# A change to a kernel

A Trainium2 kernel in Tile for eight cores. Each change is traced through the code before it is run; then its result is given, and at the end why.

## The inputs

From the reference program:

~~~python
D_MODEL = 1024
BATCH = 1
SEQ = 1024
DEPTH = 1
HEAD_DIM = 64
RWKV_HEADS = 8
RWKV_WIDTH = RWKV_HEADS * HEAD_DIM
ATT_HEADS = 8
ATT_WIDTH = ATT_HEADS * HEAD_DIM
IDX_HEADS = 8
IDX_DIM = 64
DECAY_RANK = 64
AAA_RANK = 64
GATE_RANK = 128
MAX_TOPK = 256
Q_BLOCK = 128
ROPE_THETA = 10000.0
D_FF = ((8 * D_MODEL // 3 + 255) // 256) * 256
NORM_EPS = 1e-6
LNX_EPS = 64e-5
RWKV_COLS = 3 * RWKV_WIDTH + DECAY_RANK + AAA_RANK + GATE_RANK
ATT_COLS = 3 * ATT_WIDTH
IDX_COLS = IDX_HEADS * IDX_DIM + IDX_DIM + IDX_HEADS
GATE_COLS = 2 * D_MODEL
IN_COLS = RWKV_COLS + ATT_COLS + IDX_COLS + GATE_COLS
kernel_name = "hybrid_rwkv7_dsa_gated_block"
_drawn_inputs = setup_float32
def setup_float32(seed: int = 0) -> dict:
    key = jax.random.key(0)
    ks = jax.random.split(key, 24)
    nrm = lambda k, shape, s: jax.random.normal(k, shape, jnp.float32) * s
    return {
        "x": jax.random.normal(ks[0], (BATCH, SEQ, D_MODEL), jnp.float32),
        "norm1_g": 1.0 + nrm(ks[1], (D_MODEL,), 0.05),
        "w_in": nrm(ks[2], (D_MODEL, IN_COLS), D_MODEL ** -0.5),
        "tshift_mu": jax.random.uniform(ks[3], (RWKV_COLS,), jnp.float32),
        "w_decay_up": nrm(ks[4], (DECAY_RANK, RWKV_WIDTH), 0.5 * DECAY_RANK ** -0.5),
        "w0": nrm(ks[5], (RWKV_WIDTH,), 0.5),
        "a_up": nrm(ks[6], (AAA_RANK, RWKV_WIDTH), 0.5 * AAA_RANK ** -0.5),
        "a0": nrm(ks[7], (RWKV_WIDTH,), 0.5),
        "g_up": nrm(ks[8], (GATE_RANK, RWKV_WIDTH), GATE_RANK ** -0.5),
        "k_k": 0.85 + nrm(ks[9], (RWKV_WIDTH,), 0.05),
        "k_a": 1.0 + nrm(ks[10], (RWKV_WIDTH,), 0.05),
        "r_k": nrm(ks[11], (RWKV_HEADS, HEAD_DIM), 0.1),
        "lnx_g": 1.0 + nrm(ks[12], (RWKV_WIDTH,), 0.05),
        "lnx_b": nrm(ks[13], (RWKV_WIDTH,), 0.01),
        "w_o_rwkv": nrm(ks[14], (RWKV_WIDTH, D_MODEL), RWKV_WIDTH ** -0.5),
        "w_o_att": nrm(ks[15], (ATT_WIDTH, D_MODEL), ATT_WIDTH ** -0.5),
        "w_out": nrm(ks[16], (D_MODEL, D_MODEL), D_MODEL ** -0.5),
        "norm2_g": 1.0 + nrm(ks[17], (D_MODEL,), 0.05),
        "w_ffn_in": nrm(ks[18], (D_MODEL, 2 * D_FF), D_MODEL ** -0.5),
        "w_ffn_out": nrm(ks[19], (D_FF, D_MODEL), D_FF ** -0.5),
        "normf_g": 1.0 + nrm(ks[20], (D_MODEL,), 0.05),
    }
def setup_float32(seed=0):
    import zlib
    import numpy as np
    out = dict(_drawn_inputs(seed))
    spreads = {}
    factors = {'w_decay_up': 2.862, 'k_k': 50.771, 'k_a': 2.728, 'lnx_g': 3.531, 'lnx_b': 25.071}
    for name, (base, spread) in spreads.items():
        noise = np.random.default_rng([zlib.crc32(name.encode()), seed]).standard_normal(out[name].shape)
        drawn = base * np.exp(spread * noise) if base else spread * noise
        out[name] = __import__('jax').numpy.asarray(drawn.astype(out[name].dtype))
    for name, factor in factors.items():
        out[name] = (out[name] * factor).astype(out[name].dtype)
    return out
def setup_inputs():
    return {k: jnp.asarray(v).astype(jnp.bfloat16) for k, v in setup_float32(0).items()}
~~~

## The kernel

This version passes the check below. Parts that the changes do not touch are left out, as marked.

~~~python
import numpy as np
import ml_dtypes
from concourse import mybir
import concourse.bass as bass
from concourse.kernels.custom_comms import mesh
BF = mybir.dt.bfloat16
F32 = mybir.dt.float32
AF = mybir.ActivationFunctionType
OP = mybir.AluOpType
AX = mybir.AxisListType
_ALL = ("core_a", "core_b", "hbm")
_GROUPS = [list(range(8))]
NEG = -1e30
TOPK = 256
N_BISECT = 12
NCHUNK = 8
NFI0 = 4
START_A = 12
START_B = 1
START_G = 30
OFF_A = 1
C_DECAY = float(np.exp(-0.5))
def input_shard_spec():
    return {
        "w_decay_up": (None, _ALL),
        "a_up": (None, _ALL),
        "g_up": (None, _ALL),
        "w0": (_ALL,),
        "a0": (_ALL,),
        "k_k": (_ALL,),
        "k_a": (_ALL,),
        "r_k": (_ALL, None),
        "lnx_g": (_ALL,),
        "lnx_b": (_ALL,),
    }
def _bf(a):
    return np.ascontiguousarray(np.asarray(a, np.float32).astype(ml_dtypes.bfloat16))
def _tables():
    i = np.arange(128)
    same = (i[:, None] // 64) == (i[None, :] // 64)
    ident = np.eye(128)
    incl = same & (i[:, None] <= i[None, :])
    excl = same & (i[:, None] < i[None, :])
    suf = same & (i[:, None] > i[None, :])
    lev = []
    for b in (1, 2, 4, 8, 16, 32):
        t, s = i[None, :], i[:, None]
        lev.append(((t // b) % 2 == 1) & (s // b == t // b - 1))
    m1 = lev[0].T
    cols = [ident, incl, excl, suf, excl, incl, excl, incl, m1] + lev
    idenths = np.concatenate([np.eye(64), np.eye(64)], axis=0)
    idsel = np.zeros((128, 128))
    idsel[:64, :64] = np.eye(64)
    idsel[64:, 64:] = np.eye(64)
    blk2 = np.zeros((128, 2))
    blk2[:64, 0] = 1
    blk2[64:, 1] = 1
    sel8 = np.zeros((128, 512))
    for n in range(8):
        sel8[n, n * 64:(n + 1) * 64] = 1
    cbf = np.concatenate([np.asarray(c, np.float32) for c in cols] + [idenths, idsel, blk2, sel8], axis=1)
    inv = 1.0 / (10000.0 ** (np.arange(32, dtype=np.float32) * 2.0 / 64))
    ang = np.arange(1024, dtype=np.float32)[:, None] * inv[None, :]
    cs = np.concatenate([np.cos(ang), np.sin(ang)], axis=1).astype(np.float32)
    ropek = cs.reshape(8, 128, 64).transpose(1, 0, 2)
    m = np.arange(1920)
    cb = np.where(m[None, :] - 896 <= i[:, None], 0.0, NEG)
    key = np.arange(1024)
    tie = np.stack([-(key // 256) * 256 * 2.0 ** -100, -(key % 256) * 2.0 ** -100])
    flag = np.where(np.arange(1024) < TOPK, -1e29, 0.0).astype(np.float32)
    rown = np.concatenate([cs * 0.125, flag[:, None]], axis=1).astype(np.float32)
    small = np.tile(np.arange(1, 9, dtype=np.float32)[None, :], (128, 1))
    return _bf(cbf), _bf(ropek), _bf(cb), _bf(tie), rown, small
def kernel(tc, ins, outs):
    nc = tc.nc
    V, S, G, T = nc.vector, nc.scalar, nc.gpsimd, nc.tensor
    out = outs[0]
    SYNC = mybir.DependencyInfo(mybir.DependencyClass.Sync, mybir.DependencyReason.DATA)
    t_cbf, t_ropek, t_cb, t_tie, t_rown, t_small = _tables()
    d_id = nc.inline_tensor(np.ascontiguousarray(t_cbf[:, 0:128]), name="c_id")
    d_cbf = nc.inline_tensor(np.ascontiguousarray(t_cbf[:, 128:]), name="c_cbf")
    d_ropek = nc.inline_tensor(t_ropek, name="c_ropek")
    d_cb = nc.inline_tensor(t_cb, name="c_cb")
    d_tie = nc.inline_tensor(t_tie, name="c_tie")
    d_rown = nc.inline_tensor(t_rown, name="c_rown")
    d_small = nc.inline_tensor(t_small, name="c_small")
    w_in = ins["w_in"]
    from contextlib import ExitStack
    with ExitStack() as es:
        cp = es.enter_context(tc.sbuf_pool(name="cst", bufs=1))
        wst = es.enter_context(tc.sbuf_pool(name="wst", bufs=NCHUNK))
        pp = es.enter_context(tc.psum_pool(name="ps", bufs=1))
        wb_es, wa_es = ExitStack(), ExitStack()
        wb = wb_es.enter_context(tc.sbuf_pool(name="wb", bufs=1))
        wa = wa_es.enter_context(tc.sbuf_pool(name="wa", bufs=1, side="right"))
        pools = {"a": wa, "b": wb}
        NB = {"a": 3, "b": 4, "c": 1}
        def psf(t="a"):
            return pp.tile([128, 512], F32, name="psf", tag=t, bufs=NB[t])
        def psh(t="a"):
            return pp.tile([128, 1024], BF, name="psh", tag=t, bufs=NB[t])
        def sbp(which):
            def f(shape, dt, name, tag=None, bufs=None):
                return pools[which].tile(shape, dt, name=name, tag=tag or name, **({} if bufs is None else {"bufs": bufs}))
            return f
        sb = sbp("b")
        def cst(shape, dt, name, tag=None):
            return cp.tile(shape, dt, name=name, tag=tag or name)
# ... lines 109 to 121 left out
        for i in range(1, 8):
            dma(out=xs[i][:], in_=ins["x"][0, 128 * i:128 * i + 128, :])
        wer = cst([128, 8, 520], BF, "wer")
        wwd, wrk, wwi = wer[:, :, 0:256], wer[:, :, 256:448], wer[:, :, 448:520]
        dma(out=wwd, in_=w_in[:, 1536:1792].rearrange("(k p) n -> p k n", p=128))
        dma(out=wwi, in_=w_in[:, 3840:3912].rearrange("(k p) n -> p k n", p=128))
        big = []
        def bigdma(out, in_):
            i = dma(out=out, in_=in_)
            if len(big) >= 2:
                tc.add_manual_dep(i.ins, big[-2].ins.name, SYNC, reason="pace")
            big.append(i)
            return i
        def wchunk():
            return wst.tile([128, 8, 512], BF, name="wch", tag="w")
        def wcols(c0):
            t = wchunk()
            src = w_in[:, c0:c0 + 512].rearrange("(k p) n -> p k n", p=128)
            for i in range(2):
                bigdma(t[:, 4 * i:4 * i + 4, :], src[:, 4 * i:4 * i + 4, :])
            return t
# ... lines 143 to 153 left out
        dma(out=prw[8:10, :], in_=mu[1536:1792].rearrange("(k p) -> k p", p=128))
        wkv = cst([128, 8, 128], BF, "wkv")
        for q in range(2):
            dma(out=wkv[:, :, q * 64:64 + q * 64],
                in_=w_in[:, bass.ds(pid * 64 + 2304 + 512 * q, 64)].rearrange("(k p) n -> p k n", p=128))
        wup = cst([65, 64], BF, "wup")
# ... lines 160 to 167 left out
        bigdma(cb[:], d_cb[:, bass.ds(896 - pid * 128, 1024)])
        ropek = cst([128, 8, 64], BF, "ropek")
        dma(out=ropek[:], in_=d_ropek[:, :, :])
        lng = cst([128, 2, 64], BF, "lng")
        dma(out=lng[:, 0, :], in_=ins["lnx_g"][:].partition_broadcast(128))
# ... lines 173 to 176 left out
        dma(out=tie[:], in_=d_tie[:, :])
        w_q = wcols(1792)
        w_g = [wcols(3912 + 512 * i) for i in range(4)]
        as4 = lambda t: t[:].rearrange("p a b -> p (a b)").rearrange("p (k n) -> p k n", k=4)
# ... lines 181 to 196 left out
        def load_fi(i, t=None):
            t = t if t is not None else wchunk()
            for u in range(2):
                bigdma(t[:, :, 256 * u:256 * (u + 1)],
                       ins["w_ffn_in"][:, 2816 * u + 256 * i:2816 * u + 256 * (i + 1)].rearrange("(k p) n -> p k n", p=128))
            w_fi.append(t)
# ... lines 203 to 218 left out
        def pow_rsqrt(dst, src):
            n = src.shape[1]
            G.tensor_tensor(dst, src, nh[:, 0:n], OP.pow)
        def mean_rstd(src, name):
            ssq = cst([128, 2], F32, name + "s")
            jk = sb([128, 1024], BF, "junk")
            S.activation(jk[:, 0:512], src[:, 0:512], AF.Square, accum_out=ssq[:, 0:1])
            S.activation(jk[:, 512:1024], src[:, 512:1024], AF.Square, accum_out=ssq[:, 1:2])
            ms = cst([128, 1], F32, name + "m")
            V.scalar_tensor_tensor(ms[:], ssq[:, 0:1], 1.0, ssq[:, 1:2], OP.mult, OP.add)
            V.tensor_scalar(ms[:], ms[:], 1.0 / 1024, 1e-6, OP.mult, OP.add)
            rs = cst([128, 1], F32, name + "r")
            pow_rsqrt(rs[:], ms[:])
            return rs
        def gather(dst, src, pattern="R p f -> S p R f", kind="repeat"):
            with tc.collective(replica_groups=_GROUPS, shared_outs=[dst], sems=1) as cc:
                (recv,) = cc.sems
                inc = cc.remote_dma_broadcast_einops(dst, src, remote_sem=recv, **{kind: pattern})
                cc.wait_inc(recv, inc, acquire=[dst])
        ssq = [cst([128, 1], F32, "ssq%d" % i) for i in range(9)]
        rs_ = [cst([128, 1], F32, "rs%d" % i) for i in range(9)]
        def norm_rows(x, i):
            jk = sa([128, 1024], BF, "junk", tag=("thwd", "shw")[i % 2])
            if i in (4,):
                V.scalar_tensor_tensor(jk[:], x, 1.0, x, OP.mult, OP.mult, accum_out=ssq[i][:])
            else:
                S.activation(jk[:], x, AF.Square, accum_out=ssq[i][:])
            V.tensor_scalar(ssq[i][:], ssq[i][:], 1.0 / 1024, 1e-6, OP.mult, OP.add)
            pow_rsqrt(rs_[i][:], ssq[i][:])
# ... lines 248 to 259 left out
        for k in range(5, 8):
            S.activation(uo[:, k, :], pts[:, k * 128:(k + 1) * 128], AF.Copy, scale=gcol[:, k:k + 1])
        uT = cst([128, 8, 8, 128], BF, "uT")
        def norm_half(h):
            for i in range(4 * h, 4 * h + 4):
# ... lines 265 to 271 left out
            for k in range(8):
                src = pt[k // 2][:, (k % 2) * 512:(k % 2) * 512 + 512].rearrange("p (r t) -> p r t", r=4)
                d = uT[:, 4 * h:4 * h + 4, k, :]
                if k % 2 == 1:
                    S.activation(d, src, AF.Copy, scale=gcol[:, k:k + 1])
# ... lines 277 to 284 left out
        for k in range(8):
            T.matmul(p[:, 256:328], uo[:, k, :], wwi[:, k, :], start=(k == 0), stop=(k == 7))
        S.copy(pl[:, 0:2, :].rearrange("p a t -> p (a t)"), p[:, 0:256])
        wix = cst([128, 8], F32, "wix")
        V.tensor_copy(wix[:], p[:, 320:328])
# ... lines 290 to 294 left out
        V.tensor_tensor(kt_[3][:], p[:, 288:320], rown[:, 0:32], OP.mult)
        V.tensor_tensor(ki[:, 0, :], kt_[0][:], kt_[1][:], OP.subtract)
        V.tensor_tensor(ki[:, 1, :], kt_[2][:], kt_[3][:], OP.add)
        p = psh()
        T.transpose(p[0:64, 0:128], ki[:].rearrange("p a b -> p (a b)"), ident)
        V.tensor_copy(pl[0:64, 2, :], p[0:64, 0:128])
        pg = sb([128, 8, 3, 128], BF, "pg")
        gather(pg[:].rearrange("p r a t -> p r (a t)"), pl[:].rearrange("p a t -> p (a t)"))
        norm_half(0)
        norm_half(1)
# ... lines 305 to 319 left out
        V.tensor_scalar(rkc[:], blk2, pc[:, 8:9], None, OP.mult)
        def own_proj(w, width=512):
            p = psf("b")
            for k in range(8):
                T.matmul(p[:, 0:width], uo[:, k, :], w[:, k, 0:width], start=(k == 0), stop=(k == 7))
            return p
        cosq = rown[:, 0:32].unsqueeze(1).to_broadcast([128, 8, 32])
        sinq = rown[:, 32:64].unsqueeze(1).to_broadcast([128, 8, 32])
        def rope_q(p, name, tag=None):
            v4_ = p[:].rearrange("p (h two d) -> p h two d", h=8, two=2)
            x1, x2 = v4_[:, :, 0, :], v4_[:, :, 1, :]
            r = sb([128, 8, 2, 32], BF, name, tag)
            t = [sb([128, 8, 32], F32, "rpq%d" % i) for i in range(4)]
            V.tensor_tensor(t[0][:], x1, cosq, OP.mult)
            V.tensor_tensor(t[1][:], x2, sinq, OP.mult)
            V.tensor_tensor(t[2][:], x1, sinq, OP.mult)
            V.tensor_tensor(t[3][:], x2, cosq, OP.mult)
            G.tensor_tensor(r[:, :, 0, :], t[0][:], t[1][:], OP.subtract)
            G.tensor_tensor(r[:, :, 1, :], t[2][:], t[3][:], OP.add)
            return r
        def head_t(src, name):
            dst = sb([64, 8, 128], BF, name)
            p = psh("b")
            for h in range(8):
                T.transpose(p[0:64, h * 128:(h + 1) * 128], src[:, h, :, :].rearrange("p a b -> p (a b)"), ident)
            S.copy(dst[:].rearrange("p h t -> p (h t)"), p[0:64, :])
            return dst
        def gen_rwkv():
# ... lines 348 to 350 left out
            def proj(q):
                p = psf()
                for k in range(8):
                    for h in range(2):
                        T.matmul(p[64 * h:64 * h + 64, :].rearrange("p (r t) -> p r t", r=4), wrk[:, k, q * 64:(q + 1) * 64],
                                 uT[:, 4 * h:4 * h + 4, k, :], start=(k == 0), stop=(k == 7))
                t1 = sb([128, 512], BF, "t1r", bufs=2)
                S.activation(t1[:], p[:], AF.Copy, scale=om[:, q:q + 1])
                prev = sb([128, 1], F32, "prev%d" % q)
                V.memset(prev[:], 0.0)
                S.copy(prev[64:128, :], p[0:64, 511:512])
                d = sb([128, 512], BF, "rkv%d" % q)
                V.scalar_tensor_tensor(d[:, 1:512], p[:, 0:511], pc[:, q:q + 1], t1[:, 1:512], OP.mult, OP.add)
                V.scalar_tensor_tensor(d[:, 0:1], prev[:], pc[:, q:q + 1], t1[:, 0:1], OP.mult, OP.add)
                rkv[q] = d
            def shift(g, dst):
                t1 = sb([128, 8, 128], BF, "t1w", tag="t1w%d" % g)
                src = pg[:, :, g, :]
                muc = pc[:, 6 + g:7 + g]
                V.tensor_scalar(t1[:], src, om[:, 6 + g:7 + g], None, OP.mult)
                V.scalar_tensor_tensor(dst[:, :, 1:128], src[:, :, 0:127], muc, t1[:, :, 1:128], OP.mult, OP.add)
                V.scalar_tensor_tensor(dst[:, 1:8, 0:1], src[:, 0:7, 127:128], muc, t1[:, 1:8, 0:1], OP.mult, OP.add)
                V.tensor_copy(dst[:, 0, 0:1], t1[:, 0, 0:1])
# ... lines 374 to 384 left out
            pss = psf()
            for n4 in range(4):
                T.matmul(pss[:, 2 * n4:2 * n4 + 2], sq[:, n4 * 128:(n4 + 1) * 128], blk2, start=True, stop=True)
            rn = sb([128, 8], F32, "rn")
            V.tensor_scalar(rn[:], pss[:, 0:8], 1e-24, None, OP.max)
# ... lines 390 to 405 left out
            for i, nm, sc in ((1, "Pe", -C_DECAY), (0, "Pi", C_DECAY), (0, "P", -C_DECAY), (2, "Ps", -C_DECAY)):
                if nm != "P":
                    pl_ = psf()
                    for n4 in range(4):
                        for h in range(2):
                            n = h * 4 + n4
                            T.matmul(pl_[64 * h:64 * h + 64, n4 * 128:(n4 + 1) * 128], gtok[:, n * 64:(n + 1) * 64],
                                     tri[:, i * 128:(i + 1) * 128], start=True, stop=True)
                yield
# ... lines 415 to 432 left out
            prn = psf()
            for n4 in range(4):
                for h in range(2):
                    cn = 2 * n4 + h
                    T.matmul(prn[64 * h:64 * h + 64, n4 * 128:(n4 + 1) * 128], sel8[:, cn * 64:(cn + 1) * 64], rnT[:],
                             start=True, stop=True)
            kkn = sb([128, 512], BF, "kkn")
# ... lines 440 to 446 left out
            AR = sb([128, 4, 2, 128], BF, "AR")
            v4 = lambda t: t[:].rearrange("p (n t) -> p n t", n=4)
            be = sb([128, 512], BF, "be")
# ... lines 450 to 459 left out
            XT = sb([128, 8, 128], BF, "XT")
            Tm = [sb([128, 8, 128], BF, "Tm%d" % i) for i in range(2)]
            TT = [sb([128, 8, 128], BF, "TT%d" % i) for i in range(2)]
# ... lines 463 to 465 left out
            def hs(n):
                return slice(64 * (n // 4), 64 * (n // 4) + 64)
            def cs(n):
                return slice((n % 4) * 128, (n % 4 + 1) * 128)
# ... lines 470 to 489 left out
            def amask(l):
                for g in range(2):
                    gs = slice(4 * g, 4 * g + 4)
                    (G if l > 1 else V).tensor_tensor(AmT[l][:, gs, :], XT[:, gs, :], b4(lev[l]), OP.mult)
            for l in range(1, 4):
                amask(l)
            GR = sb([128, 8, 384], BF, "GR")
            for n in range(8):
# ... lines 498 to 502 left out
                if n % 2 == 0:
                    S.copy(GR[:, n, :], p[:, 0:384])
                    G.tensor_tensor(GR[:, n, :], GR[:, n, :], m_r3, OP.mult)
                else:
                    V.tensor_tensor(GR[:, n, :], p[:, 0:384], m_r3, OP.mult)
            cur = 0
            for l in range(1, 6):
                am = AmT[l]
                nxt = 1 - cur
                Q = [sb([128, 4, 128], BF, "Qs%d" % g, bufs=2) for g in range(2)]
                for g in range(2):
# ... lines 514 to 516 left out
                    yield
                    (S.copy if g == 0 else V.tensor_copy)(Q[g][:].rearrange("p a b -> p (a b)"), pq[:])
                for g in range(2):
                    gs = slice(4 * g, 4 * g + 4)
# ... lines 521 to 532 left out
                    yield
                    S.copy(TT[nxt][:, gs, :].rearrange("p a b -> p (a b)"), p2[:])
                if l < 3:
                    amask(l + 3)
# ... lines 537 to 548 left out
            VT = sb([128, 4, 128], BF, "VT", tag="exPe")
            BST = sb([128, 4, 128], BF, "BST", tag="exPi")
            KST = sb([128, 4, 128], BF, "KST", tag="qm")
            RHS = sb([128, 8, 2, 64], BF, "RHS", tag="mk1")
            pA, pB = psh(), psh()
            for n4 in range(4):
                c = slice(n4 * 128, (n4 + 1) * 128)
                c2 = slice(512 + n4 * 128, 640 + n4 * 128)
                T.transpose(pA[:, c], v_s[:, c], ident)
                T.transpose(pA[:, c2], AR[:, n4, 0, :], ident)
                T.transpose(pB[:, c], bs[:, c], ident)
                T.transpose(pB[:, c2], ks[:, c], ident)
            yield
            S.copy(VT[:].rearrange("p n c -> p (n c)"), pA[:, 0:512])
            for h in range(2):
                S.copy(RHS[:, 4 * h:4 * h + 4, 0, :], pA[:, 512:1024].rearrange("p (n c) -> p n c", n=4)[:, :, 64 * h:64 * h + 64])
            S.copy(BST[:].rearrange("p n c -> p (n c)"), pB[:, 0:512])
            S.copy(KST[:].rearrange("p n c -> p (n c)"), pB[:, 512:1024])
            def vt(n):
                return VT[:, n % 4, 64 * (n // 4):64 * (n // 4) + 64]
# ... lines 569 to 586 left out
            gs_ = sb([128, 8, 64], BF, "gs_", tag="be")
            S.copy(gs_[:].rearrange("p n c -> p (n c)"), pgt[:])
            pbn = psf()
            for n4 in range(4):
                T.matmul(pbn[:, 2 * n4:2 * n4 + 2], rkm[:, n4 * 128:(n4 + 1) * 128], rkc[:], start=True, stop=True)
            yield
            bon = sb([128, 8], F32, "bon")
# ... lines 594 to 601 left out
            WU = sb([128, 8, 128], BF, "WU", tag="shw")
            for g in range(2):
# ... lines 604 to 607 left out
                yield
                (S.copy if g else V.tensor_copy)(WU[:, 4 * g:4 * g + 4, :].rearrange("p a b -> p (a b)"), p[:])
            yield
            MT = sb([64, 16, 64], BF, "MT", tag="thwd")
            NN = [sb([64, 8, 64], BF, "NN%d" % g, tag="Tm%d" % g) for g in range(2)]
            RT = sb([64, 8, 128], BF, "RT", tag="t1w0")
            YL = sb([128, 8, 64], F32, "YL", tag="sgd")
            for g in range(2):
                hb = slice(64 * g, 64 * g + 64)
                for e in range(2):
# ... lines 618 to 624 left out
                        T.matmul(pmn[0:64, cm], WU[eb, n, 0:64], BST[eb, i, hb], start=True, stop=False)
                        T.matmul(pmn[0:64, cm], idsel[g], dpc[:, c8, :], start=False, stop=True)
                        T.matmul(pmn[0:64, cn], BST[eb, i, hb], WU[eb, n, 64:128], start=True, stop=False)
                        T.matmul(pmn[0:64, cn], KST[eb, i, hb], VT[eb, i, hb], start=False, stop=True)
                    yield
                    mtv = MT[:].rearrange("p (n e) c -> p n e c", e=2)[:, 4 * g:4 * g + 4, e, :]
                    nnv = NN[g][:].rearrange("p (n e) c -> p n e c", e=2)[:, :, e, :]
                    S.copy(mtv, pmn[0:64, 0:256].rearrange("p (n c) -> p n c", n=4))
                    V.tensor_copy(nnv, pmn[0:64, 256:512].rearrange("p (n c) -> p n c", n=4))
            yield
            St = sb([64, 16, 64], BF, "St", tag="t1w1")
            V.memset(St[:, 0, :], 0.0)
            V.tensor_copy(St[:, 1, :], NN[0][:, 0, :])
            for c in range(1, 15):
                p = psf()
                T.matmul(p[0:64, 0:64], ident[0:64, 0:64], NN[c // 8][:, c % 8, :], start=True, stop=False)
                T.matmul(p[0:64, 0:64], MT[:, c, :], St[:, c, :], start=False, stop=True)
                yield
                S.copy(St[:, c + 1, :], p[0:64, 0:64])
            for g in range(2):
                prt = psf()
                for i in range(4):
                    n = 4 * g + i
                    cc = slice(i * 128, (i + 1) * 128)
                    T.matmul(prt[0:64, cc], WU[:, n, 0:64], GR[:, n, 0:128], start=True, stop=False)
                    T.matmul(prt[0:64, cc], idsel[g], AR[:, i, 1, :], start=False, stop=True)
                yield
                S.copy(RT[:, 4 * g:4 * g + 4, :].rearrange("p a b -> p (a b)"), prt[0:64, :])
            pyl = psf()
            for n in range(8):
                cc = slice(n * 64, (n + 1) * 64)
                T.matmul(pyl[:, cc], GR[:, n, 0:128], WU[:, n, 64:128], start=True, stop=False)
                T.matmul(pyl[:, cc], GR[:, n, 256:384], vt(n), start=False, stop=True)
            yield
            S.copy(YL[:].rearrange("p n c -> p (n c)"), pyl[:])
            ysend = sb([128, 8, 64], BF, "ysend", tag="rkv0")
            for g in range(2):
                gs = slice(4 * g, 4 * g + 4)
                py = psf()
                for i in range(4):
                    n = 4 * g + i
                    for e in range(2):
                        T.matmul(py[64 * e:64 * e + 64, i * 64:(i + 1) * 64], RT[:, n, 64 * e:64 * e + 64], St[:, 2 * n + e, :],
                                 start=True, stop=True)
                yield
                yv = sb([128, 4, 64], F32, "yv", tag="t1r", bufs=2)
                V.tensor_tensor(yv[:], py[:, 0:256].rearrange("p (n c) -> p n c", n=4), YL[:, gs, :], OP.add)
                ysq = sb([128, 4, 64], F32, "ysq", tag="Qs0", bufs=2)
                S.activation(ysq[:], yv[:], AF.Square)
                sm = sb([128, 4], F32, "sm", bufs=2)
                V.tensor_reduce(sm[:], yv[:], AX.X, OP.add)
                yield
                mean = sb([128, 4], F32, "mean", bufs=2)
                V.tensor_scalar(mean[:], sm[:], 1.0 / 64, None, OP.mult)
                m2 = sb([128, 4], F32, "m2", bufs=2)
                V.tensor_tensor(m2[:], mean[:], mean[:], OP.mult)
                sqs = sb([128, 4], F32, "sqs", bufs=2)
                V.tensor_reduce(sqs[:], ysq[:], AX.X, OP.add)
                yield
                var = sb([128, 4], F32, "var", bufs=2)
                V.scalar_tensor_tensor(var[:], sqs[:], 1.0 / 64, m2[:], OP.mult, OP.subtract)
                V.tensor_scalar(var[:], var[:], 0.0, 64e-5, OP.max, OP.add)
                rstd = sb([128, 4], F32, "rstd", bufs=2)
                pow_rsqrt(rstd[:], var[:])
                yield
                yc = sb([128, 4, 64], F32, "yc", tag="Qs1", bufs=2)
                V.tensor_tensor(yc[:], yv[:], mean[:].unsqueeze(2).to_broadcast([128, 4, 64]), OP.subtract)
                V.tensor_tensor(yc[:], yc[:], gl[:, gs, :], OP.mult)
                V.tensor_tensor(yc[:], yc[:], rstd[:].unsqueeze(2).to_broadcast([128, 4, 64]), OP.mult)
                V.tensor_tensor(ysend[:, gs, :], yc[:], h2[:, gs, :], OP.add)
            gather(yrecv[:], ysend[:], "R P S F -> S P R F", "rearrange")
        def gen_att():
            qi = rope_q(own_proj(w_qi), "qi")
            awx = cst([128, 8], F32, "awx")
            S.activation(awx[:], wix[:], AF.Abs)
            sgx = cst([128, 8], F32, "sgx")
            S.activation(sgx[:], wix[:], AF.Sign)
            qiT = head_t(qi, "qiT")
            yield
            dsg = sb([128, 8, 128], BF, "dsg")
            for h in range(0, 8, 2):
                V.tensor_scalar(dsg[:, h, :], ident, sgx[:, h:h + 1], None, OP.mult)
            Bm2 = sb([128, 2], F32, "Bm2")
            sco = sb([128, 1024], F32, "sco")
            s16 = sb([128, 1024], BF, "s16")
            for hf in range(2):
                sc_ = psf("c")
                prevs = None
                for h in range(9):
                    if h < 8:
                        use_act = h % 2 == 0
                        p = psf("b")
                        T.matmul(p[:].rearrange("p (r t) -> p r t", r=4), qiT[:, h, :], pg[0:64, 4 * hf:4 * hf + 4, 2, :], start=True, stop=True)
                        sr = sb([128, 512], BF, "sr", tag="rpq%d" % (h % 4))
                        if use_act:
                            S.activation(sr[:], p[:], AF.Relu, scale=awx[:, h:h + 1])
                        else:
                            V.tensor_scalar(sr[:], p[:], 0.0, wix[:, h:h + 1], OP.max, OP.mult)
                    if prevs is not None:
                        T.matmul(sc_[:], prevs[0], prevs[1], start=(h == 1), stop=False)
                    prevs = (dsg[:, h, :] if use_act else ident, sr[:])
                    yield
                T.matmul(sc_[:], ones[0:2, :], tie[:, 512 * hf:512 * hf + 512], start=False, stop=True)
                V.tensor_reduce(Bm2[:, hf:hf + 1], sc_[:], AX.X, OP.max, apply_absolute_value=True)
                V.tensor_tensor(sco[:, 512 * hf:512 * hf + 512], sc_[:], cb[:, 512 * hf:512 * hf + 512], OP.add)
                S.copy(s16[:, 512 * hf:512 * hf + 512], sco[:, 512 * hf:512 * hf + 512])
                yield
            yield
            kvs = sb([128, 8, 64], BF, "kvs", tag="qiT")
            vsend = sb([128, 8, 64], BF, "vsend")
            for n4 in range(2):
                p = psf("b")
                for i in range(4):
                    for k in range(8):
                        T.matmul(p[:, i * 128:(i + 1) * 128], uT[:, 4 * n4 + i, k, :], wkv[:, k, :], start=(k == 0), stop=(k == 7))
                yield
                pv = p[:].rearrange("p (i c) -> p i c", i=4)
                S.copy(kvs[:, 4 * n4:4 * n4 + 4, :], pv[:, :, 0:64])
                S.copy(vsend[:, 4 * n4:4 * n4 + 4, :], pv[:, :, 64:128])
            kvr = sb([128, 8, 2, 32], BF, "kvr")
            kv5 = kvs[:].rearrange("p n (two d) -> p n two d", two=2)
            cosk, sink = ropek[:, :, 0:32], ropek[:, :, 32:64]
            tk4 = sb([128, 4, 8, 32], BF, "tk4", tag="dsg")
            tk = [tk4[:, i] for i in range(4)]
            G.tensor_tensor(tk[0], kv5[:, :, 0, :], cosk, OP.mult)
            G.tensor_tensor(tk[1], kv5[:, :, 1, :], sink, OP.mult)
            G.tensor_tensor(tk[2], kv5[:, :, 0, :], sink, OP.mult)
            G.tensor_tensor(tk[3], kv5[:, :, 1, :], cosk, OP.mult)
            G.tensor_tensor(kvr[:, :, 0, :], tk[0], tk[1], OP.subtract)
            G.tensor_tensor(kvr[:, :, 1, :], tk[2], tk[3], OP.add)
            kT = head_t(kvr, "kT")
            karr = cst([64, 8, 1024], BF, "karr", tag="uT")
            gather(karr[:], kT[:].rearrange("p n t -> p (n t)"))
            varr = cst([128, 8, 512], BF, "varr", tag="wer")
            gather(varr[:], vsend[:].rearrange("p n t -> p (n t)"))
            yield
            q_ = rope_q(own_proj(w_q), "qq", "qi")
            qT = head_t(q_, "qT")
            yield
            wc = sb([128, N_BISECT + 1], F32, "wc")
            V.tensor_tensor(wc[:, 0:1], Bm2[:, 0:1], Bm2[:, 1:2], OP.max)
            V.tensor_scalar(wc[:, 0:1], wc[:, 0:1], 1.001, 1e-20, OP.mult, OP.add)
            for i in range(N_BISECT):
                V.tensor_scalar(wc[:, i + 1:i + 2], wc[:, i:i + 1], 0.5, None, OP.mult)
            mid = sb([128, 1], F32, "mid", bufs=2)
            V.memset(mid[:], 0.0)
            gej = sb([128, 1024], BF, "gej", tag="ge")
            for i in range(N_BISECT):
                cnt = sb([128, 1], F32, "cnt", bufs=2)
                V.tensor_scalar(gej[:], s16[:], mid[:], None, OP.is_ge, OP.add, accum_out=cnt[:])
                sg = sb([128, 1], F32, "sg", bufs=2)
                V.tensor_scalar(sg[:], cnt[:], float(TOPK), -0.5, OP.is_ge, OP.add)
                md2 = sb([128, 1], F32, "mid", bufs=2)
                V.scalar_tensor_tensor(md2[:], sg[:], wc[:, i:i + 1], mid[:], OP.mult, OP.add)
                mid = md2
                if i % 2:
                    yield
            lo = sb([128, 1], F32, "lo")
            V.tensor_tensor(lo[:], mid[:], wc[:, N_BISECT:N_BISECT + 1], OP.subtract)
            hi = sb([128, 1], F32, "hi")
            V.tensor_tensor(hi[:], mid[:], wc[:, N_BISECT:N_BISECT + 1], OP.add)
            chi = sb([128, 1], F32, "chi")
            ge = sb([128, 1024], F32, "ge")
            V.tensor_scalar(ge[:], s16[:], hi[:], None, OP.is_ge, OP.add, accum_out=chi[:])
            V.scalar_tensor_tensor(ge[:], ge[:], NEG, sco[:], OP.mult, OP.add)
            m8 = sb([128, 8], F32, "m8")
            V.max(m8[:], ge[:])
            rr = sb([128, 1], F32, "rr")
            V.tensor_scalar(rr[:], chi[:], -1.0, float(TOPK), OP.mult, OP.add)
            oh = sb([128, 8], F32, "oh")
            hit = sb([128, 1], F32, "hit")
            V.tensor_scalar(oh[:], small[:], rr[:], None, OP.is_equal, OP.add, accum_out=hit[:])
            oh2 = sb([128, 8], F32, "oh2")
            thr = sb([128, 1], F32, "thr")
            V.scalar_tensor_tensor(oh2[:], oh[:], 1.0, m8[:], OP.mult, OP.mult, accum_out=thr[:])
            V.tensor_scalar(hit[:], hit[:], -1.0, 1.0, OP.mult, OP.add)
            V.scalar_tensor_tensor(thr[:], hit[:], lo[:], thr[:], OP.mult, OP.add)
            V.tensor_tensor(thr[:], thr[:], rown[:, 64:65], OP.add)
            mb = sb([128, 1024], BF, "mb", tag="kT")
            V.tensor_scalar(mb[:], sco[:], thr[:], NEG, OP.is_lt, OP.mult)
            rsum = sb([128, 8, 2], F32, "rsum")
            pes, pTs, pss_ = {}, {}, {}
            def att_s(h):
                pS = [psf("b"), psf("b")]
                nm = sb([128, 2], F32, "nm", bufs=3)
                for hf in range(2):
                    cc = slice(512 * hf, 512 * hf + 512)
                    T.matmul(pS[hf][:], qT[:, h, :], karr[:, h, cc], start=True, stop=False)
                    T.matmul(pS[hf][:], ident, mb[:, cc], start=False, stop=True)
                    V.tensor_reduce(nm[:, hf:hf + 1], pS[hf][:], AX.X, OP.max, negate=True)
                nmx = sb([128, 1], F32, "nmx", bufs=3)
                V.tensor_tensor(nmx[:], nm[:, 0:1], nm[:, 1:2], OP.min)
                pe = sb([128, 1024], BF, "pe", tag=("ge", "sco")[h % 2])
                for hf in range(2):
                    S.activation(pe[:, 512 * hf:512 * hf + 512], pS[hf][:], AF.Exp, bias=nmx[:], accum_out=rsum[:, h, hf:hf + 1])
                pes[h] = pe
            def att_t(h):
                ptp = psh("a" if done["A"] else "c")
                pe = pes.pop(h)
                for n in range(8):
                    T.transpose(ptp[:, n * 128:(n + 1) * 128], pe[:, n * 128:(n + 1) * 128], ident)
                pT = sb([128, 8, 128], BF, "pT", tag=("qiT", "dsg")[h % 2])
                pTv = pT[:].rearrange("p n t -> p (n t)")
                if h % 2:
                    V.tensor_copy(pTv[:], ptp[:])
                else:
                    V.tensor_copy(pTv[:, 0:512], ptp[:, 0:512])
                    S.copy(pTv[:, 512:1024], ptp[:, 512:1024])
                pTs[h] = pT
            def att_v(h):
                po = psf("a" if done["A"] else "c")
                pT = pTs.pop(h)
                for n in range(8):
                    T.matmul(po[:, 0:64], pT[:, n, :], varr[:, h, n * 64:(n + 1) * 64], start=(n == 0), stop=(n == 7))
                rv = sb([128, 1], F32, "rv", bufs=2)
                V.tensor_tensor(rv[:], rsum[:, h, 0:1], rsum[:, h, 1:2], OP.add)
                V.reciprocal(rv[:], rv[:])
                V.tensor_scalar(yb[:, h, :], po[:, 0:64], rv[:], None, OP.mult)
            for i in range(10):
                if i < 8:
                    att_s(i)
                    yield
                if 1 <= i < 9:
                    att_t(i - 1)
                    yield
                if i >= 2:
                    att_v(i - 2)
                    yield
        def gen_gate():
            for i in range(4):
                p = own_proj(w_g[i])
                yield
                S.activation(thg[:, 512 * i:512 * (i + 1)], p[:], AF.Tanh, scale=0.5)
        yrecv = cst([128, 8, 64], BF, "yrecv")
        thg = cst([128, 2048], BF, "thg")
        yb = cst([128, 8, 64], BF, "yb")
        def step(g, n=1):
            for _ in range(n):
                if next(g, "end") == "end":
                    return False
            return True
        done = {"A": False}
        gA, gB, gG = gen_rwkv(), gen_att(), gen_gate()
        step(gB, START_B)
        step(gA, START_A)
        runB = True
        nstep = 0
        w_fo = []
        wfo_d = ins["w_ffn_out"].rearrange("(k p) n -> p k n", p=128)
        def fo_load(j):
            nk = 4 if j < 5 else 2
            for u in range(2):
                bigdma(w_fo[j][:, u * nk // 2:(u + 1) * nk // 2, :], wfo_d[:, 4 * j + u * nk // 2:4 * j + (u + 1) * nk // 2, :])
        while runB or not done["A"]:
            if not done["A"]:
                with tc.high_priority(offset=OFF_A):
                    done["A"] = not step(gA)
                if done["A"]:
                    wa_es.close()
                    lp = es.enter_context(tc.sbuf_pool(name="late", bufs=1, side="right", reuse_waits="tile"))
                    pools["a"] = lp
                    sa = sbp("a")
                    for j in range(2):
                        load_fi(NFI0 + j, sa([128, 8, 512], BF, "wfx%d" % j))
                    for i in range(6):
                        w_fo.append(sa([128, 4 if i < 5 else 2, 1024], BF, "wfo%d" % i))
                    fo_load(0)
                    fo_load(1)
            if runB:
                runB = step(gB)
            nstep += 1
            if nstep > START_G and nstep % 4 == 0:
                step(gG)
        step(gG, 100)
        wb_es.close()
        lq = es.enter_context(tc.sbuf_pool(name="lateb", bufs=1, reuse_waits="tile"))
        pools["b"] = lq
        g2b = sb([128, 1024], BF, "g2b")
        dma(out=g2b[:], in_=ins["norm2_g"][:].partition_broadcast(128))
        for i in range(NFI0 + 2, 11):
            load_fi(i)
            if i - NFI0 < 6:
                fo_load(i - NFI0)
        for j in range(11 - NFI0, 6):
            fo_load(j)
        gfb = sb([128, 1024], BF, "gfb")
        dma(out=gfb[:], in_=ins["normf_g"][:].partition_broadcast(128))
        yT = sb([128, 2, 4, 128], BF, "yT")
        mg = [sb([128, 1024], F32, "mg%d" % j) for j in range(2)]
        for j, src, wv in ((1, yb, voa), (0, yrecv, vor)):
            p = psh()
            for k in range(4):
                T.transpose(p[:, k * 128:(k + 1) * 128], src[:, 2 * k:2 * k + 2, :].rearrange("p a b -> p (a b)"), ident)
            V.tensor_copy(yT[:, j].rearrange("p k t -> p (k t)"), p[:, 0:512])
            for hf in range(2):
                cc = slice(512 * hf, 512 * hf + 512)
                p2 = psf()
                for k in range(4):
                    T.matmul(p2[:], yT[:, j, k, :], wv[:, k, cc], start=(k == 0), stop=(k == 3))
                V.scalar_tensor_tensor(mg[j][:, cc], thg[:, 1024 * j + 512 * hf:1024 * j + 512 * hf + 512], 1.0, p2[:], OP.add, OP.mult)
        mer = sb([128, 1024], BF, "mer")
        for hf in range(2):
            cc = slice(512 * hf, 512 * hf + 512)
            V.tensor_tensor(mer[:, cc], mg[0][:, cc], mg[1][:, cc], OP.add)
        def transpose_rows(src, name, scale=1.0):
            dst = sb([128, 8, 128], BF, name)
            for hf in range(2):
                p = psh()
                for k in range(4):
                    T.transpose(p[:, k * 128:(k + 1) * 128], src[:, (4 * hf + k) * 128:(4 * hf + k + 1) * 128], ident)
                d = dst[:, 4 * hf:4 * hf + 4, :].rearrange("p k t -> p (k t)")
                if hf == 0:
                    V.tensor_scalar(d, p[:, 0:512], scale, None, OP.mult)
                else:
                    S.activation(d, p[:, 0:512], AF.Copy, scale=scale)
            return dst
        mT = transpose_rows(mer, "mT", 0.5)
        h1 = sb([128, 1024], F32, "h1", tag="mg1")
        for hf in range(2):
            cc = slice(512 * hf, 512 * hf + 512)
            p = psf()
            for k in range(8):
                T.matmul(p[:], mT[:, k, :], w_out[hf][:, k, :], start=(k == 0), stop=(k == 7))
            V.tensor_tensor(h1[:, cc], p[:], xo[:, cc], OP.add)
        def rms(src, gb, name, tag):
            rs = mean_rstd(src, name)
            o = sb([128, 1024], BF, name, tag)
            for hf in range(2):
                cc = slice(512 * hf, 512 * hf + 512)
                V.scalar_tensor_tensor(o[:, cc], src[:, cc], rs[:], gb[:, cc], OP.mult, OP.mult)
            return o
# ... lines 956 to 977 left out
        of = rms(h3, gfb, "of", "mer")
        oall = cst([128, 8, 1024], BF, "oall", tag="uT")
        gather(oall[:], of[:])
        dma(out=out[0].rearrange("(r p) n -> p r n", p=128), in_=oall[:])
~~~

## The check

Each version is built for the chip and then run in the instruction-level simulator with its race detector on. The run must end, and the outputs must be finite and agree with the reference within bounds. A version can fail by a data race, a semaphore race, a deadlock, NaN or inf, wrong values, a read of memory that it has not written, or a refusal by the build. The simulator fills memory that was never written with NaN and refuses most reads of bytes that still belong to an earlier tile. Tile gives a tile its slot at its first write; tiles of one tag take their slots in the order in which the code first writes them, while other ready work may be reordered; a deadlock over slots is found when the kernel is built. The race detector takes semaphore waits and drains, with what follows from them, as order. Queue order serves between TensorE's matmuls and transposes, except in the row-tile case below; on another engine it does not order a compute instruction's write after an earlier compute instruction's read, whatever the distance. It also counts as data races, when nothing orders them, two engines on one PSUM bank and 32-partition quadrant, reads included; two matmuls from different row tiles of one tiling mode into one bank and quadrant; and two Pool instructions in which different Q7 cores both read or both write the same 16 partitions, the cores being counted from each operand's start partition. A wait on an engine's compute instruction covers its earlier compute instructions. Most reads of SBUF or PSUM bytes last written under another tensor's name are refused, padding included.

## Change 1, to the kernel above

~~~diff
--- before.py
+++ after.py
@@ -15,8 +15,7 @@
 N_BISECT = 12
 NCHUNK = 8
 NFI0 = 4
-START_A = 12
-START_B = 1
+START_A = 30
 START_G = 30
 OFF_A = 1
 C_DECAY = float(np.exp(-0.5))
@@ -702,7 +701,7 @@
             qiT = head_t(qi, "qiT")
             yield
             dsg = sb([128, 8, 128], BF, "dsg")
-            for h in range(0, 8, 2):
+            for h in (0, 2, 3, 4, 6):
                 V.tensor_scalar(dsg[:, h, :], ident, sgx[:, h:h + 1], None, OP.mult)
             Bm2 = sb([128, 2], F32, "Bm2")
             sco = sb([128, 1024], F32, "sco")
@@ -712,7 +711,7 @@
                 prevs = None
                 for h in range(9):
                     if h < 8:
-                        use_act = h % 2 == 0
+                        use_act = h % 2 == 0 or h == 3
                         p = psf("b")
                         T.matmul(p[:].rearrange("p (r t) -> p r t", r=4), qiT[:, h, :], pg[0:64, 4 * hf:4 * hf + 4, 2, :], start=True, stop=True)
                         sr = sb([128, 512], BF, "sr", tag="rpq%d" % (h % 4))
@@ -729,37 +728,6 @@
                 V.tensor_tensor(sco[:, 512 * hf:512 * hf + 512], sc_[:], cb[:, 512 * hf:512 * hf + 512], OP.add)
                 S.copy(s16[:, 512 * hf:512 * hf + 512], sco[:, 512 * hf:512 * hf + 512])
                 yield
-            yield
-            kvs = sb([128, 8, 64], BF, "kvs", tag="qiT")
-            vsend = sb([128, 8, 64], BF, "vsend")
-            for n4 in range(2):
-                p = psf("b")
-                for i in range(4):
-                    for k in range(8):
-                        T.matmul(p[:, i * 128:(i + 1) * 128], uT[:, 4 * n4 + i, k, :], wkv[:, k, :], start=(k == 0), stop=(k == 7))
-                yield
-                pv = p[:].rearrange("p (i c) -> p i c", i=4)
-                S.copy(kvs[:, 4 * n4:4 * n4 + 4, :], pv[:, :, 0:64])
-                S.copy(vsend[:, 4 * n4:4 * n4 + 4, :], pv[:, :, 64:128])
-            kvr = sb([128, 8, 2, 32], BF, "kvr")
-            kv5 = kvs[:].rearrange("p n (two d) -> p n two d", two=2)
-            cosk, sink = ropek[:, :, 0:32], ropek[:, :, 32:64]
-            tk4 = sb([128, 4, 8, 32], BF, "tk4", tag="dsg")
-            tk = [tk4[:, i] for i in range(4)]
-            G.tensor_tensor(tk[0], kv5[:, :, 0, :], cosk, OP.mult)
-            G.tensor_tensor(tk[1], kv5[:, :, 1, :], sink, OP.mult)
-            G.tensor_tensor(tk[2], kv5[:, :, 0, :], sink, OP.mult)
-            G.tensor_tensor(tk[3], kv5[:, :, 1, :], cosk, OP.mult)
-            G.tensor_tensor(kvr[:, :, 0, :], tk[0], tk[1], OP.subtract)
-            G.tensor_tensor(kvr[:, :, 1, :], tk[2], tk[3], OP.add)
-            kT = head_t(kvr, "kT")
-            karr = cst([64, 8, 1024], BF, "karr", tag="uT")
-            gather(karr[:], kT[:].rearrange("p n t -> p (n t)"))
-            varr = cst([128, 8, 512], BF, "varr", tag="wer")
-            gather(varr[:], vsend[:].rearrange("p n t -> p (n t)"))
-            yield
-            q_ = rope_q(own_proj(w_q), "qq", "qi")
-            qT = head_t(q_, "qT")
             yield
             wc = sb([128, N_BISECT + 1], F32, "wc")
             V.tensor_tensor(wc[:, 0:1], Bm2[:, 0:1], Bm2[:, 1:2], OP.max)
@@ -800,8 +768,40 @@
             V.tensor_scalar(hit[:], hit[:], -1.0, 1.0, OP.mult, OP.add)
             V.scalar_tensor_tensor(thr[:], hit[:], lo[:], thr[:], OP.mult, OP.add)
             V.tensor_tensor(thr[:], thr[:], rown[:, 64:65], OP.add)
-            mb = sb([128, 1024], BF, "mb", tag="kT")
+            mb = sb([128, 1024], BF, "mb", tag="s16")
             V.tensor_scalar(mb[:], sco[:], thr[:], NEG, OP.is_lt, OP.mult)
+            yield "topk"
+            kvs = sb([128, 8, 64], BF, "kvs", tag="ge")
+            vsend = sb([128, 8, 64], BF, "vsend")
+            for n4 in range(2):
+                p = psf("b")
+                for i in range(4):
+                    for k in range(8):
+                        T.matmul(p[:, i * 128:(i + 1) * 128], uT[:, 4 * n4 + i, k, :], wkv[:, k, :], start=(k == 0), stop=(k == 7))
+                yield
+                pv = p[:].rearrange("p (i c) -> p i c", i=4)
+                S.copy(kvs[:, 4 * n4:4 * n4 + 4, :], pv[:, :, 0:64])
+                S.copy(vsend[:, 4 * n4:4 * n4 + 4, :], pv[:, :, 64:128])
+            kvr = sb([128, 8, 2, 32], BF, "kvr")
+            kv5 = kvs[:].rearrange("p n (two d) -> p n two d", two=2)
+            cosk, sink = ropek[:, :, 0:32], ropek[:, :, 32:64]
+            tk4 = sb([128, 4, 8, 32], BF, "tk4", tag="dsg")
+            tk = [tk4[:, i] for i in range(4)]
+            G.tensor_tensor(tk[0], kv5[:, :, 0, :], cosk, OP.mult)
+            G.tensor_tensor(tk[1], kv5[:, :, 1, :], sink, OP.mult)
+            G.tensor_tensor(tk[2], kv5[:, :, 0, :], sink, OP.mult)
+            G.tensor_tensor(tk[3], kv5[:, :, 1, :], cosk, OP.mult)
+            G.tensor_tensor(kvr[:, :, 0, :], tk[0], tk[1], OP.subtract)
+            G.tensor_tensor(kvr[:, :, 1, :], tk[2], tk[3], OP.add)
+            kT = head_t(kvr, "kT")
+            karr = cst([64, 8, 1024], BF, "karr", tag="uT")
+            gather(karr[:], kT[:].rearrange("p n t -> p (n t)"))
+            varr = cst([128, 8, 512], BF, "varr", tag="wer")
+            gather(varr[:], vsend[:].rearrange("p n t -> p (n t)"))
+            yield
+            q_ = rope_q(own_proj(w_q), "qq", "qi")
+            qT = head_t(q_, "qT")
+            yield
             rsum = sb([128, 8, 2], F32, "rsum")
             pes, pTs, pss_ = {}, {}, {}
             def att_s(h):
@@ -858,6 +858,9 @@
         yrecv = cst([128, 8, 64], BF, "yrecv")
         thg = cst([128, 2048], BF, "thg")
         yb = cst([128, 8, 64], BF, "yb")
+        def upto(g, mark):
+            while next(g, mark) != mark:
+                pass
         def step(g, n=1):
             for _ in range(n):
                 if next(g, "end") == "end":
@@ -865,7 +868,7 @@
             return True
         done = {"A": False}
         gA, gB, gG = gen_rwkv(), gen_att(), gen_gate()
-        step(gB, START_B)
+        upto(gB, "topk")
         step(gA, START_A)
         runB = True
         nstep = 0
~~~

### Trace

1. Hunks in order.
 (a) `START_B` goes and `START_A` becomes 30; these set how far each generator is advanced before the loop.
 (b) `dsg` is filled for h in (0, 2, 3, 4, 6).
 (c) `use_act` is also true for h == 3.
 (d) The block from `kvs` to `qT` leaves its place after scoring. It touches tags qiT, vsend, dsg, kvr, kT, uT, wer, qi, rpq0 to rpq3, qT and PSUM "b".
 (e) `mb` goes to tag "s16". After it come `yield "topk"` and the moved block, with `kvs` now on tag "ge".
 (f) `upto` is added and replaces `step(gB, START_B)`.

2. Hunk (a): does a use of `START_B` remain? Its one printed use, `step(gB, START_B)`, is the line replaced.

3. Hunks (b) and (c): is `dsg[:, 3, :]` written before it is read, and does the value agree? For h = 3, `S.activation(sr[:], p[:], AF.Relu, scale=awx[:, h:h+1])` gives relu(|w|·p) = |w|·relu(p). The matmul with `dsg[:, 3, :]`, identity times sign(w), restores w·relu(p), which the Vector form gave directly.
 Trips: h = 0 sets prevs to dsg 0. h = 1 issues it with start=True and sets ident. h = 3 sets dsg 3, issued at h = 4. h = 7 has use_act False and sets ident. h = 8 skips the body, issues h = 7's pair, and leaves a prevs that nothing issues. The read set {0, 2, 3, 4, 6} equals the written set, and no slice at index 8 is formed because use_act is still False.
 ScalarE reads PSUM and writes SBUF here, which is legal. `sr` for h = 3 and h = 7 share tag rpq3. The h = 3 matmul is issued at h = 4, before the h = 7 tile is first written, so the slot can free.

4. Hunk (d): does anything between scoring and topk need what moved out? The remaining lines read Bm2, s16, sco, small and rown, none of which the block writes. qT, karr and varr are first read in `att_s` and `att_v`, after the new place. The block's waits (uT, ropek, the two gathers) move with it. The ordering they gave to `att_s` remains, since Tile tracks the tiles.

5. `mb` on "s16": is s16 still to be read? Its last read is `V.tensor_scalar(ge[:], s16[:], hi[:], ...)`, earlier than mb's first write. mb reads `sco` and `thr`, not s16, so obtaining the slot needs nothing of mb's own. Both tiles are 1024 BF, 2048 bytes a partition. No later tile uses "s16", so mb stays for all eight `att_s` calls. This closes.

6. `kvs` on "ge": the first-write order is gej, ge, kvs, pe(0), pe(2), and so on. gej is finished with bisection trip 11. ge's last read is `V.max(m8[:], ge[:])`, before kvs's first `S.copy`. kvs is last read by the four Pool products. pe(0) comes after those in code. The largest tile, ge, is 4096 bytes; kvs takes 1024. Could pe(0) be needed before kvs is released? Its inputs qT and karr come later than kvr, so there is no cycle.

7. The other tags. "qiT": qiT, then pT(0), with qiT's last reads in scoring. "dsg": dsg, tk4, pT(1); dsg's last matmul is in scoring, and tk4's Pool reads precede pT(1). "qi": qi, then qq. "rpq0" to "rpq3": rope_q's temporaries, the sr tiles, then the second rope_q, in code order. "kT" now holds only kT. "sco": sco's last read is mb's compare, before pe(1). No printed tag is added or grows, so the SBUF sum does not rise.

8. karr and varr: does a uT or wer reader in the rwkv generator come after they take the slots? If a proj were traced after karr, karr would wait on a reader of the tile it replaces, a deadlock. The generator has 30 steps before the loop, and one more precedes each gB step. karr is traced in the third gB step after topk, so at least 33 gA steps precede it. Formerly: 12, plus 21 loop steps for scoring and its extra yield, 2 for kvs, and the next, about 36. So the margin shrinks by about three steps and needs a look.
 The calls of proj are in the left-out lines. Its results rkv feed the `pss` norm and the decay loop's consumers, and the printed yields after that are many: five levels of four yields, and the WU and MT stages. The printed uT and wer readers in gA are only proj's. More than 30 steps before the last proj would need an unlikely number of unseen yields. Taken as closed on what is printed.

9. Peer writes into karr: could a fast core write into a slow core's uT? `gather` opens `tc.collective(... shared_outs=[dst])` and acquires dst at the wait; ready signals are part of the collective, and its slot depends on uT's accessors. All eight cores trace the same program, so the order pg, karr, varr, yrecv is common. gA's own gather lies far beyond step 33: fourteen yields of the state scan alone come before it.

10. Hunk (f): does `upto` end, and does step survive the string? Plain yields give None, which differs from "topk"; the marked yield ends the loop. Later `step(gB)` compares with "end". Nothing is skipped: the next step resumes at kvs.

11. The loop's tail. After topk, gB yields 2 + 1 + 1 + 24 = 28 times and ends on step 29. gG starts at nstep 32, so its held "b" tile no longer overlaps gB at all. If done["A"] is still False, `att_t` and `att_v` all use "c" with one slot. Each ptp is copied out inside `att_t` before the next po is written, so every tile is released ahead of its successor. sc_ is gone by then.

12. DMA slots: w_q is read later, so a chunk reusing its slot waits longer. Is there a cycle? `own_proj(w_q)` needs uo and w_q only. The later big transfers feed gate, output and FFN stages, which nothing in gB awaits. This is a delay only.

13. Pool pairs: the moved products and the subtract and add all start at partition 0, so each Q7 core keeps its own 16 partitions. The tk reads after writes are ordered by Tile's semaphores. PSUM use is unchanged: 3 + 4 + 1 = 8 banks.

14. Weighing: no fault was found. The riskiest new access is karr taking uT's slot with gA at 33 steps, closed by `step(gA, START_A)` with 30 standing before the loop. Next is kvs in "ge", closed by `V.max(m8[:], ge[:])` preceding it. The forecast is that the version passes; the remaining doubt lies in the unseen rwkv lines.

Verdict before the run: it passes the check (chance of passing: 88 in 100).

### Result

The version passed the check.

## Why change 1 passed

A near version deadlocked:

~~~text
concourse.bass_interp.DeadlockException: Deadlock detected!
Tile kT_1091 (needed by I-1101, InstTensorCopy from kernel.py::344) is waiting for a slot of tag 'kT' (without tag= or offset=, a tile's tag is its name) of pool 'wb' (bufs=1); all of that tag's slots are held by mb_701.
Tile wch_200 (needed by I-201, InstDMACopy from kernel.py::129) is waiting for a slot of tag 'w' of pool 'wst' (bufs=8); all of that tag's slots are held by wch_176, wch_179, wch_182, wch_185, wch_188, wch_191, wch_194, wch_197.
If the tiles on a line above must be live at the same time, raise bufs= for their tag or give some of them another tag.
[cut]
~~~

From that version to this one:

~~~diff
--- before.py
+++ after.py
@@ -769,5 +769,5 @@
             V.scalar_tensor_tensor(thr[:], hit[:], lo[:], thr[:], OP.mult, OP.add)
             V.tensor_tensor(thr[:], thr[:], rown[:, 64:65], OP.add)
-            mb = sb([128, 1024], BF, "mb", tag="kT")
+            mb = sb([128, 1024], BF, "mb", tag="s16")
             V.tensor_scalar(mb[:], sco[:], thr[:], NEG, OP.is_lt, OP.mult)
             yield "topk"
~~~

The easiest break was `mb`. The change makes `mb` before `kT`, and `mb` must live until the last `T.matmul(pS[hf][:], ident, mb[:, cc], ...)` of the eight `att_s` calls. Those calls also read `karr`, which `gather(karr[:], kT[:]...)` fills from `kT`.

The near version kept `tag="kT"`. Its message says `kT_1091` waits for a slot of tag 'kT', with bufs=1, held by `mb_701`. So `kT` needs `mb` released, `mb` needs `att_s` done, and `att_s` needs `kT`: a cycle. The wait for `wch_200` is likely a consequence: the eight chunks that hold the slots wait for readers that had not been scheduled when the build stuck, but the message does not name those readers. Tile found this while building, so no program reached a chip.

`mb = sb([128, 1024], BF, "mb", tag="s16")` prevents it. The last read of `s16` is `V.tensor_scalar(ge[:], s16[:], hi[:], ...)`, before `mb`'s first write. No later printed tile takes that tag, and both tiles are 2048 bytes a partition.

In the kernel before the change `mb` had tag "kT" safely, because `kT` was written and gathered before `mb`. The rule, that a one-slot tag's next tile waits for release of the earlier one in code order, comes from Tile's settled behaviour and the message.

The trace in hindsight. The forecast was right. Step 5 decided it: `mb` takes the slot of the dead `s16` and nothing follows it there; step 7's "kT now holds only kT" completes it. The trace never spelled out the cycle that the near version shows, and step 14 ranked `karr` on `uT` and `kvs` on `ge` as riskier. Step 8 was too strong where it called a `proj` traced after `karr` a deadlock: `karr` would only wait for that reader, as step 12 says of the chunks, and a cycle needs the reader to wait in turn on something behind `karr`. Steps 8 and 12 rested on left-out lines: the yields around `proj`, and the users of the weight chunks. The pass settles, for this build, that 33 gA steps before `karr` (30 plus 3, against 36 formerly, 12 plus 24) and the later release of `w_q` cause no deadlock.

To carry over. When a block moves past a tile that shares its one-slot tag, check the new order of first writes: if the tile now first lives until work that needs the second, give one of the two another tag, such as one whose earlier tile is already dead, or give the shared tag a second slot.
